# A change to a kernel

A Trainium2 kernel in Tile. Each change is traced through the code before it is run; then its result is given, and at the end why.

## The inputs

From the reference program:

~~~python
D_MODEL = 1024
BATCH = 1
SEQ = 1024
DEPTH = 1
DEC_BATCH = 8
DEC_SEQ = 8
PAST_LEN = 8192
PAGE_SIZE = 128
D_MIX = D_MODEL
A_HEADS = 4
A_WIDTH = D_MIX // 4
A_HEAD_DIM = A_WIDTH // A_HEADS
CHUNK = 128
B_WIDTH = D_MIX // 4
CONV_B = 3
C_WIDTH = D_MIX // 2
SSM_HEAD_DIM = 64
SSM_HEADS = C_WIDTH // SSM_HEAD_DIM
SSM_GROUPS = 2
SSM_HPG = SSM_HEADS // SSM_GROUPS
D_STATE = 128
CONV_C = 4
SSD_CHUNK = 128
SSM_CONV_DIM = C_WIDTH + 2 * SSM_GROUPS * D_STATE
D_FF = 4 * D_MODEL
EPS = 1e-5
D_IN = 2 * A_WIDTH + 3 * B_WIDTH + C_WIDTH + SSM_CONV_DIM + SSM_HEADS
kernel_name = "hybrid_chunkmlp_shortconv_ssd_decoder_step"
_drawn_inputs = setup_inputs
def setup_inputs(seed: int = 0) -> dict:
    key = jax.random.key(seed)
    ks = jax.random.split(key, 24)
    nrm = lambda k, shape, s: jax.random.normal(k, shape, jnp.float32) * s
    dt0 = jnp.exp(jax.random.uniform(ks[10], (DEPTH, SSM_HEADS), jnp.float32)
                  * (np.log(0.1) - np.log(0.001)) + np.log(0.001))
    return {
        "x_prompt": nrm(ks[0], (BATCH, SEQ, D_MODEL), 1.0),
        "x_sample": nrm(ks[1], (DEC_BATCH, DEC_SEQ, D_MODEL), 1.0),
        "state_conv": nrm(ks[2], (DEPTH, DEC_BATCH, CONV_B - 1, B_WIDTH), 0.5),
        "state_ssm_conv": nrm(ks[3], (DEPTH, DEC_BATCH, CONV_C - 1, SSM_CONV_DIM), 1.0),
        "state_ssm": nrm(ks[4], (DEPTH, DEC_BATCH, SSM_HEADS, SSM_HEAD_DIM, D_STATE), 0.1),
        "norm1": 1.0 + nrm(ks[5], (DEPTH, D_MODEL), 0.02),
        "w_in": nrm(ks[6], (DEPTH, D_MODEL, D_IN), D_MODEL ** -0.5),
        "w_s": nrm(ks[7], (DEPTH, A_HEADS, CHUNK, CHUNK), CHUNK ** -0.5),
        "b_s": nrm(ks[8], (DEPTH, A_HEADS, CHUNK), 0.1),
        "conv_w": nrm(ks[9], (DEPTH, CONV_B, B_WIDTH), CONV_B ** -0.5),
        "ssm_conv_w": nrm(ks[11], (DEPTH, CONV_C, SSM_CONV_DIM), CONV_C ** -0.5),
        "ssm_conv_b": nrm(ks[12], (DEPTH, SSM_CONV_DIM), 0.02),
        "dt_bias": dt0 + jnp.log(-jnp.expm1(-dt0)),
        "a_log": jnp.log(jax.random.uniform(ks[13], (DEPTH, SSM_HEADS), jnp.float32, 1.0, 16.0)),
        "d_skip": 1.0 + nrm(ks[14], (DEPTH, SSM_HEADS), 0.02),
        "ssm_norm": 1.0 + nrm(ks[15], (DEPTH, C_WIDTH), 0.02),
        "w_out": nrm(ks[16], (DEPTH, D_MIX, D_MODEL), D_MIX ** -0.5),
        "norm2": 1.0 + nrm(ks[17], (DEPTH, D_MODEL), 0.02),
        "w_ff1": nrm(ks[18], (DEPTH, D_MODEL, D_FF), D_MODEL ** -0.5),
        "w_ff2": nrm(ks[19], (DEPTH, D_FF, D_MODEL), D_FF ** -0.5),
        "final_norm": 1.0 + nrm(ks[20], (D_MODEL,), 0.02),
    }
def setup_inputs(seed=0):
    import zlib
    import numpy as np
    out = dict(_drawn_inputs(seed))
    spreads = {}
    factors = {'d_skip': 5.107, 'ssm_norm': 4.669, 'norm2': 3.635, 'final_norm': 8.776, 'b_s': 5.525}
    for name, (base, spread) in spreads.items():
        noise = np.random.default_rng([zlib.crc32(name.encode()), seed]).standard_normal(out[name].shape)
        drawn = base * np.exp(spread * noise) if base else spread * noise
        out[name] = __import__('jax').numpy.asarray(drawn.astype(out[name].dtype))
    for name, factor in factors.items():
        out[name] = (out[name] * factor).astype(out[name].dtype)
    return out
~~~

## The kernel

This version passes the check below. Parts that the changes do not touch are left out, as marked.

~~~python
import itertools
from contextlib import ExitStack
import concourse.bass as bass
import concourse.tile as tile
from concourse import mybir
F32 = mybir.dt.float32
F32R = mybir.dt.float32r
BF16 = mybir.dt.bfloat16
AF = mybir.ActivationFunctionType
ALU = mybir.AluOpType
PSUM = bass.MemoryType.PSUM
DRAM = bass.MemoryType.DRAM
P = 128
D = 1024
KT = D // P
SEQ = 1024
NB = 8
NJ = 8
TS = NB * NJ
T = SEQ + TS
L = 128
NC = SEQ // L
H = 8
HD = 64
NF = 32
EPS = 1e-5
CH = ((0, 364), (364, 364), (728, 360))
NH = T // 2
NQ = NH // 2
FB = 4
NFB = NF // FB
# ... lines 32 to 37 left out
NT = 4
NW = NQ // NT
NR = 32
PCOLS = {}
def _layout():
    o = 0
    for name, n in (("g1", 8), ("wdt", 64), ("eps", 1), ("ones", 128), ("dtb", 8), ("alog", 8), ("sconvw", 32),
                    ("sconvb", 8), ("ident", 128), ("tri", 128), ("btri", 64), ("btrid", 64),
                    ("bones", 64), ("bmask", 8), ("mask4", 4), ("cmask", 120), ("eye64", 64), ("eye2", 8), ("sst", 192),
                    ("convw", 6), ("cst", 32), ("dskip", 4), ("g2", 8), ("gf", 8), ("snorm", 4),
                    ("bs", 4), ("bss", 4), ("wst", 512), ("wsst", 256)):
        PCOLS[name] = (o, n)
        o += n
    return o
PC = _layout()
PC_A = PCOLS["eps"][0] + 1
PC_B = PCOLS["convw"][0]
PC_W = PCOLS["wst"][0]
HC = (0, 256, 1024)
N_WARM = 8
F_BG, F_CG, F_HB, F_Z, F_XS, F_B, F_C = 4, 6, 8, 10, 14, 18, 20
F_U, F_V = 0, 2
W_IN_ORDER = (F_B, F_B + 1, F_C, F_C + 1, F_XS, F_XS + 1, F_XS + 2, F_XS + 3, F_CG, F_HB, F_BG, F_CG + 1,
              F_HB + 1, F_BG + 1, F_Z, F_Z + 1, F_Z + 2, F_Z + 3, F_V, F_V + 1, F_U, F_U + 1)
def body(nc, tc, I, O):
    ctx = ExitStack()
    V, S, G, PE, SY = nc.vector, nc.scalar, nc.gpsimd, nc.tensor, nc.sync
    const = ctx.enter_context(tc.tile_pool(name="const", bufs=1))
    wstp = ctx.enter_context(tc.tile_pool(name="wstp", bufs=2))
    whlp = ctx.enter_context(tc.tile_pool(name="whlp", bufs=2))
    bigp = ctx.enter_context(tc.tile_pool(name="bigp", bufs=1))
    midp = ctx.enter_context(tc.tile_pool(name="midp", bufs=8))
    statp = ctx.enter_context(tc.tile_pool(name="statp", bufs=1))
    dram = ctx.enter_context(tc.tile_pool(name="dram", bufs=1, space=DRAM))
    cp = const.tile([P, PC_W], F32, name="cp")
    big = bigp.tile([P, KT * 2 * T], F32R, name="big")
    def C(name):
        o, n = PCOLS[name]
        return cp[:, o:o + n]
    def load_w(src):
        st = wstp.tile([P, 1024], F32, name="wst")
        SY.dma_start(out=st, in_=src)
        return st
    def split_w(st, cuts=(0, 1024), pool=None):
        w = (pool or whlp).tile([P, 2, 1024], F32R, name="whl")
        for a, b in zip(cuts, cuts[1:]):
            S.copy(out=w[:, 0, a:b], in_=st[:, a:b])
            V.tensor_tensor(out=w[:, 1, a:b], in0=st[:, a:b], in1=w[:, 0, a:b].bitcast(F32),
                            op=ALU.subtract)
        return w
    w_plan = [I["w_in"][f] for f in W_IN_ORDER] + [I["w_out"][f] for f in range(KT)] * 2
    w_st, w_sp = {}, {}
    w_pos = [0]
    def w_load(i):
        if i < len(w_plan) and i not in w_st:
            w_st[i] = load_w(w_plan[i])
    def w_split(i):
        if i < len(w_plan) and i not in w_sp:
            w_sp[i] = split_w(w_st[i], HC if i == 0 else (0, 1024))
    def next_w():
        i = w_pos[0]
        w_pos[0] += 1
        w_load(i)
        w_split(i)
        w_load(i + 1)
        w_split(i + 1)
        w_load(i + 2)
        return w_sp[i]
    def mm3(ps, w, k, xt, c0, n, start, stop):
        hi, lo = w[:, 0, k * P:(k + 1) * P], w[:, 1, k * P:(k + 1) * P]
        xh, xl = xt[:, 0, c0:c0 + n], xt[:, 1, c0:c0 + n]
        PE.matmul(ps[:, :n], hi, xh, start=start, stop=False)
        PE.matmul(ps[:, :n], lo, xh, start=False, stop=False)
        PE.matmul(ps[:, :n], hi, xl, start=False, stop=stop)
    def gemm_units(w, xts, ks, evac, hooks=(), first=None):
        for c, (c0, n) in enumerate(CH):
            ps = first if first is not None and c == 0 else gp.tile([P, 512], F32, name="gps", tag="g")
            for i, k in enumerate(ks):
                mm3(ps, w, k, xts[k], c0, n, i == 0, i == len(ks) - 1)
            if c < len(hooks):
                hooks[c]()
            evac(c, ps)
            yield
    def gemm(w, xts, ks, evac, hooks=(), first=None):
        for _ in gemm_units(w, xts, ks, evac, hooks, first):
            pass
    def gemm_k_outer(w, xts, ks, evac):
        pss = [gp.tile([P, 512], F32, name="gps", tag="g") for _ in CH]
        for i, k in enumerate(ks):
            for ps, (c0, n) in zip(pss, CH):
                mm3(ps, w, k, xts[k], c0, n, i == 0, i == len(ks) - 1)
        for c, ps in enumerate(pss):
            evac(c, ps)
    def rms_scale(psums, tp, ttag, ss, dst, nfeat, parts=True):
        if parts:
            hi = tp.tile([P, T], F32R, name="rhi", tag=ttag)
            lo = tp.tile([P, T], F32R, name="rlo", tag=ttag)
            S.copy(out=hi, in_=ss)
            V.tensor_tensor(out=lo, in0=ss, in1=hi.bitcast(F32), op=ALU.subtract)
            for ps, (c0, n) in zip(psums, CH):
                PE.matmul(ps[:, :n], ones, hi[:, c0:c0 + n], start=True, stop=False)
                PE.matmul(ps[:, :n], ones, lo[:, c0:c0 + n], start=False, stop=True)
        v = tp.tile([P, T], F32, name="rv", tag=ttag)
        t = tp.tile([P, T], F32, name="rt", tag=ttag)
        for ps, (c0, n) in zip(psums, CH):
            if not parts:
                PE.matmul(ps[:, :n], C("ones"), ss[:, c0:c0 + n], start=True, stop=True)
            S.activation(out=t[:, c0:c0 + n], in_=ps[:, :n], func=AF.Ln, bias=C("eps"),
                         scale=1.0 / nfeat)
            V.tensor_scalar(out=v[:, c0:c0 + n], in0=ps[:, :n], scalar1=1.0 / nfeat, scalar2=EPS,
                            op0=ALU.mult, op1=ALU.add)
        S.activation(out=dst, in_=t, func=AF.Exp, scale=-0.5)
        for c0, n in CH:
            cs = slice(c0, c0 + n)
            V.tensor_tensor(out=t[:, cs], in0=dst[:, cs], in1=dst[:, cs], op=ALU.mult)
            V.scalar_tensor_tensor(out=t[:, cs], in0=t[:, cs], scalar=-0.5, in1=v[:, cs],
                                   op0=ALU.mult, op1=ALU.mult)
            V.scalar_tensor_tensor(out=dst[:, cs], in0=t[:, cs], scalar=1.5, in1=dst[:, cs],
                                   op0=ALU.add, op1=ALU.mult)
    p1 = ExitStack()
    tmpp = p1.enter_context(tc.tile_pool(name="tmpp", bufs=2))
    cbp = p1.enter_context(tc.tile_pool(name="cbp", bufs=2))
    catp = p1.enter_context(tc.tile_pool(name="catp", bufs=2))
    sml = p1.enter_context(tc.tile_pool(name="sml", bufs=1))
    pps = ExitStack()
    gp = pps.enter_context(tc.tile_pool(name="gp", bufs=3, space=PSUM))
    ap = pps.enter_context(tc.tile_pool(name="ap", bufs=5, space=PSUM))
    ones = const.tile([P, P], F32R, name="onesr")
    def aslots():
        return [ap.tile([P, 512], F32, name="aps", tag="a") for _ in CH]
    ss = statp.tile([P, T], F32, name="ss")
    rstd = statp.tile([P, T], F32, name="rstd")
    wdt = sml.tile([P, KT, 32], F32, name="wdt")
    G.memset(wdt, 0.0)
    warm = tmpp.tile([P, 512], BF16, name="warm", tag="t")
    G.memset(warm, 0.0)
    wps = ap.tile([P, 512], F32, name="aps", tag="a")
    for i in range(N_WARM):
        PE.matmul(wps, warm[:, :P], warm, start=i == 0, stop=i == N_WARM - 1)
    xg = []
    xts = []
    for k in range(KT):
        xt = midp.tile([P, 1112], F32, name="xt", tag="mid")
        xts.append(xt)
        if k == 0:
            SY.dma_start(out=xt[:, :364], in_=I["xT"][k][:, :364])
            S.dma_start(out=cp[:, :PC_A], in_=I["cpack"][:, :PC_A])
            st0 = w_st[0] = wstp.tile([P, 1024], F32, name="wst")
# ... lines 186 to 194 left out
    def square(k):
        xt = xts[k][:, :T]
        S.activation(out=ss if k == 0 else xt, in_=xt, func=AF.Square)
    def add_square(k):
        if k > 0:
            V.tensor_tensor(out=ss, in0=ss, in1=xts[k][:, :T], op=ALU.add)
    V.tensor_tensor(out=wdt[:, :, 0:8], in0=C("wdt").rearrange("p (k m) -> p k m", m=8),
                    in1=C("g1").unsqueeze(2).broadcast_to([P, KT, 8]), op=ALU.mult)
    psd = ap.tile([P, 512], F32, name="aps", tag="a")
    DTQ = SEQ // 4
    def dt_products(k):
        parts = [(j, 0, DTQ, j * DTQ) for j in range(4)] + [(j, DTQ, 32, SEQ + 32 * j) for j in range(2)]
        for j, o, n, t in parts:
            PE.matmul(psd[32 * j:32 * j + 32, o:o + n], wdt[:, k], xts[k][:, t:t + n],
                      start=k == 0 and o == 0, stop=k == KT - 1, skip_group_check=True)
    for k in range(KT):
        xt = xts[k]
        dt_products(k)
        b = big[:, k * 2 * T:(k + 1) * 2 * T].rearrange("p (h t) -> p h t", h=2)
        g = C("g1")[:, k:k + 1]
        for a, e in (((0, 364), (364, T)) if k == 0 else ((0, T),)):
            if k > 2:
                S.activation(out=b[:, 0, a:e], in_=xt[:, a:e], func=AF.Identity, scale=g)
            else:
                V.tensor_scalar(out=b[:, 0, a:e], in0=xt[:, a:e], scalar1=g, scalar2=None, op0=ALU.mult)
        if k == 0:
            w_split(0)
        V.scalar_tensor_tensor(out=b[:, 1], in0=xt[:, :T], scalar=g, in1=b[:, 0].bitcast(F32),
                               op0=ALU.mult, op1=ALU.subtract)
        if k:
            square(k - 1)
        if k > 2:
            add_square(k - 2)
        xg.append(b)
    w_split(1)
    square(KT - 1)
    add_square(KT - 2)
    add_square(KT - 1)
    def evac_mul(c, ps, dst, rhs=None):
        rhs = rstd if rhs is None else rhs
        c0, n = CH[c]
        V.tensor_tensor(out=dst[:, c0:c0 + n], in0=ps[:, :n], in1=rhs[:, c0:c0 + n], op=ALU.mult)
    def pad_parts(buf, pad, src, c):
        c0, n = CH[c]
        if c < 2:
            return [(buf[:, pad + c0:pad + c0 + n], src[:, :n], lambda a: a[:, c0:c0 + n])]
        m, w = SEQ - c0, NJ + pad
        sb = buf[:, pad + SEQ:pad + SEQ + NB * w].rearrange("p (b w) -> p b w", w=w)
        rows = lambda a: a.rearrange("p (b w) -> p b w", w=NJ)
        return [(buf[:, pad + c0:pad + SEQ], src[:, :m], lambda a: a[:, c0:SEQ]),
                (sb[:, :, pad:], rows(src[:, m:n]), lambda a: rows(a[:, SEQ:T]))]
    def evac_pad(c, ps, buf, pad, rhs=None):
        rhs = rstd if rhs is None else rhs
        for o, i, tok in pad_parts(buf, pad, ps, c):
            V.tensor_tensor(out=o, in0=i, in1=tok(rhs), op=ALU.mult)
    S.copy(out=ones, in_=C("ones"))
    stC = sml.tile([P, 8, 27], F32, name="stC")
    xcS = sml.tile([P, 8, TS], F32, name="xcS")
    mids = {}
    def conv_c(i, buf):
        sb = buf[:, 3 + SEQ:].rearrange("p (b w) -> p b w", w=11)
        G.tensor_copy(out=stC[:, i, 0:3], in_=buf[:, SEQ:SEQ + 3])
        G.tensor_copy(out=stC[:, i, 3:27].rearrange("p (b w) -> p b w", w=3), in_=sb[:, :, 8:11])
        o = midp.tile([P, 1112], F32, name="xc", tag="mid")
        w = C("sconvw")[:, i * 4:i * 4 + 4]
        S.activation(out=o, in_=buf[:, 0:1112], func=AF.Identity, scale=w[:, 0:1],
                     bias=C("sconvb")[:, i:i + 1])
        for k in range(1, 4):
            V.scalar_tensor_tensor(out=o, in0=buf[:, k:k + 1112], scalar=w[:, k:k + 1], in1=o,
                                   op0=ALU.mult, op1=ALU.add)
        S.activation(out=o, in_=o, func=AF.Silu)
        G.tensor_copy(out=xcS[:, i].rearrange("p (b w) -> p b w", w=NJ),
                      in_=o[:, 1024:1112].rearrange("p (b w) -> p b w", w=11)[:, :, 3:11])
        mids[i] = o
    def new_buf(pad, prev):
        w = NJ + pad
        buf = cbp.tile([P, 1115], F32, name="cb", tag="cb")
        G.memset(buf[:, 0:pad], 0.0)
        G.tensor_copy(out=buf[:, pad + SEQ:pad + SEQ + NB * w].rearrange("p (b w) -> p b w", w=w)[:, :, 0:pad],
                      in_=prev.rearrange("p (b w) -> p b w", w=pad))
        return buf
    def proj_c(i, hooks=()):
        buf = new_buf(3, C("sst")[:, i * 24:(i + 1) * 24])
        gemm(next_w(), xg, range(KT), lambda c, ps: evac_pad(c, ps, buf, 3), hooks)
        conv_c(i, buf)
    ps0 = [gp.tile([P, 512], F32, name="gps", tag="g") for _ in CH]
    w0 = next_w()
    for k in range(KT):
        for h in range(2):
            for ps, (c0, n) in zip(ps0, CH):
                PE.matmul(ps[:, :n], w0[:, 0, k * P:(k + 1) * P], xg[k][:, h, c0:c0 + n],
                          start=k == 0 and h == 0, stop=k == KT - 1 and h == 1)
            if h == 0:
                for ps, (c0, n) in zip(ps0, CH):
                    PE.matmul(ps[:, :n], w0[:, 1, k * P:(k + 1) * P], xg[k][:, 0, c0:c0 + n],
                              start=False, stop=False)
    buf = new_buf(3, C("sst")[:, 4 * 24:5 * 24])
    for c in range(3):
        for o, i, tok in pad_parts(buf, 3, ps0[c], c):
            S.copy(out=o, in_=i)
    dtT = tmpp.tile([P, T], F32, name="dtT", tag="t")[:, :DTQ + 32]
    S.copy(out=dtT[:, :DTQ], in_=psd[:, :DTQ])
    S.copy(out=dtT[:64, DTQ:], in_=psd[:64, DTQ:DTQ + 32])
    buf5 = new_buf(3, C("sst")[:, 5 * 24:6 * 24])
    gemm(next_w(), xg, range(KT), lambda c, ps: evac_pad(c, ps, buf5, 3),
         first=ap.tile([P, 512], F32, name="aps", tag="a"), hooks=[lambda: rms_scale(aslots(), catp, "yb", ss, rstd, D, False)])
    for c in range(3):
        for o, i, tok in pad_parts(buf, 3, ps0[c], c):
            V.tensor_tensor(out=o, in0=o, in1=tok(rstd), op=ALU.mult)
    conv_c(4, buf)
    for j in range(4):
        r = slice(32 * j, 32 * j + 32)
        V.tensor_tensor(out=dtT[r, :DTQ], in0=dtT[r, :DTQ], in1=rstd[r, j * DTQ:(j + 1) * DTQ], op=ALU.mult)
        if j < 2:
            V.tensor_tensor(out=dtT[r, DTQ:], in0=dtT[r, DTQ:], in1=rstd[r, SEQ + 32 * j:SEQ + 32 * j + 32],
                            op=ALU.mult)
    conv_c(5, buf5)
    xb = sml.tile([P, 9, 8], F32, name="xb")
    ee = sml.tile([P, 9, 8], F32, name="ee")
    e2 = sml.tile([P, 9, 8], F32, name="e2")
    s2 = sml.tile([P, 9, 8], F32, name="s2")
    dt = sml.tile([P, 9, 8], F32, name="dt")
    av = sml.tile([P, 9, 8], F32, name="av")
    na = sml.tile([P, 8], F32, name="na")
    dpv = []
    def dt_tokens(cs):
        if not dpv:
            dps = ap.tile([P, 512], F32, name="aps", tag="a")
            dpv.append(dps[:, :72].rearrange("p (c h) -> p c h", h=8))
        for c in cs:
            if c < NC:
                o = 32 * (c // 2)
# ... lines 327 to 332 left out
    def softplus():
# ... lines 334 to 336 left out
        V.tensor_tensor(out=xb[:, 0:NC], in0=dpv[0][:, 0:NC], in1=bias8, op=ALU.add)
        V.tensor_tensor(out=xb[:TS, NC], in0=dpv[0][:TS, NC], in1=C("dtb")[:TS], op=ALU.add)
        S.activation(out=ee, in_=xb, func=AF.Abs)
        S.activation(out=ee, in_=ee, func=AF.Exp, scale=-1.0)
        V.tensor_scalar(out=e2, in0=ee, scalar1=2.0, scalar2=None, op0=ALU.add)
        V.reciprocal(out=e2, in_=e2)
        V.tensor_tensor(out=ee, in0=ee, in1=e2, op=ALU.mult)
        V.tensor_tensor(out=s2, in0=ee, in1=ee, op=ALU.mult)
        V.tensor_scalar(out=e2, in0=s2, scalar1=2.0 / 17, scalar2=2.0 / 15, op0=ALU.mult, op1=ALU.add)
        for q in (13, 11, 9, 7, 5, 3, 1):
            V.tensor_tensor(out=e2, in0=e2, in1=s2, op=ALU.mult)
            V.tensor_scalar(out=e2, in0=e2, scalar1=2.0 / q, scalar2=None, op0=ALU.add)
        V.tensor_tensor(out=e2, in0=e2, in1=ee, op=ALU.mult)
        V.scalar_tensor_tensor(out=dt, in0=xb, scalar=0.0, in1=e2, op0=ALU.max, op1=ALU.add)
        S.activation(out=na, in_=C("alog"), func=AF.Exp)
        V.tensor_scalar(out=na, in0=na, scalar1=-1.0, scalar2=None, op0=ALU.mult)
        V.tensor_tensor(out=av, in0=dt, in1=na.unsqueeze(1).broadcast_to([P, 9, 8]), op=ALU.mult)
    asm = sml.tile([TS, NB, 8], F32, name="asm")
    cum = sml.tile([P, 64], F32, name="cum")
    cumS = sml.tile([P, 8], F32, name="cumS")
    cumT = sml.tile([64, L], F32, name="cumT")
    cumTS = sml.tile([8, TS], F32, name="cumTS")
    scr = dram.tile([64, L], F32, name="scr")
    scrS = dram.tile([8, TS], F32, name="scrS")
    ecum = sml.tile([P, 64], F32, name="ecum")
    ecumS = sml.tile([P, 8], F32, name="ecumS")
    cd = sml.tile([P, 64], F32, name="cd")
    cdS = sml.tile([P, NB, 8], F32, name="cdS")
    dend = sml.tile([P, 64], F32, name="dend")
    dendS = sml.tile([TS, 8], F32, name="dendS")
    def cumsums():
        aP = av[:, 0:NC].rearrange("p c h -> p (c h)")
        aS = av[:TS, NC]
        V.tensor_tensor(out=asm, in0=aS.unsqueeze(1).broadcast_to([TS, NB, 8]),
                        in1=C("bmask")[:TS].unsqueeze(2).broadcast_to([TS, NB, 8]), op=ALU.mult)
        cps = ap.tile([P, 512], F32, name="aps", tag="a")
# ... lines 373 to 380 left out
        V.tensor_copy(out=cumT, in_=cps[:64, 256:384])
        V.tensor_copy(out=cumTS, in_=cps[:8, 384:448])
        V.tensor_copy(out=cum, in_=cps[:, 0:64])
        V.tensor_copy(out=cumS, in_=cps[:, 192:200])
        SY.dma_start(out=scr, in_=cumT)
        SY.dma_start(out=scrS, in_=cumTS)
        V.tensor_tensor(out=dend, in0=cps[:, 64:128], in1=cum, op=ALU.subtract)
        V.tensor_tensor(out=dendS, in0=cps[:TS, 200:208], in1=cumS[:TS], op=ALU.subtract)
# ... lines 389 to 393 left out
        S.activation(out=cdS, in_=cps[:, 128:192].rearrange("p (b h) -> p b h", h=8), func=AF.Exp)
    for i, hooks in ((6, [lambda: dt_tokens((0, 1, 2)), lambda: dt_tokens((3, 4, 5)), softplus]), (7, ()), (0, ()), (1, [cumsums]), (2, ()), (3, ())):
        proj_c(i, hooks)
    S.dma_start(out=O["stC"], in_=stC)
    stB = sml.tile([P, 2, 18], F32, name="stB")
    catB = []
    V.tensor_tensor(out=ss, in0=rstd, in1=rstd, op=ALU.mult)
    def proj_b(i):
        cg = tmpp.tile([P, T], F32, name="cg", tag="t")
        yield from gemm_units(next_w(), xg, range(KT),
                              lambda c, ps: evac_mul(c, ps, cg, ss))
        buf = new_buf(2, C("cst")[:, i * 16:(i + 1) * 16])
        yield from gemm_units(next_w(), xg, range(KT),
                              lambda c, ps: evac_pad(c, ps, buf, 2, cg))
        sb = buf[:, 2 + SEQ:2 + SEQ + 80].rearrange("p (b w) -> p b w", w=10)
        G.tensor_copy(out=stB[:, i, 0:2], in_=buf[:, SEQ:SEQ + 2])
        G.tensor_copy(out=stB[:, i, 2:18].rearrange("p (b w) -> p b w", w=2), in_=sb[:, :, 8:10])
        y = catp.tile([P, T], F32, name="yb", tag="yb")
        yield from gemm_units(next_w(), xg, range(KT),
                              lambda c, ps: evac_mul(c, ps, y))
        cv = cbp.tile([P, 1115], F32, name="cv", tag="cb")
        w = C("convw")[:, i * 3:i * 3 + 3]
        W = 1104
        S.activation(out=cv[:, :W], in_=buf[:, 0:W], func=AF.Identity, scale=w[:, 0:1])
        for k in range(1, 3):
            V.scalar_tensor_tensor(out=cv[:, :W], in0=buf[:, k:k + W], scalar=w[:, k:k + 1],
                                   in1=cv[:, :W], op0=ALU.mult, op1=ALU.add)
        V.tensor_tensor(out=y[:, :SEQ], in0=y[:, :SEQ], in1=cv[:, :SEQ], op=ALU.mult)
        V.tensor_tensor(out=y[:, SEQ:].rearrange("p (b w) -> p b w", w=NJ),
                        in0=y[:, SEQ:].rearrange("p (b w) -> p b w", w=NJ),
                        in1=cv[:, SEQ:SEQ + 80].rearrange("p (b w) -> p b w", w=10)[:, :, 2:10],
                        op=ALU.mult)
        catB.append(y)
    p2 = ExitStack()
    ssd = p2.enter_context(tc.tile_pool(name="ssd", bufs=2))
    hT = ssd.tile([P, 512], F32, name="hT", bufs=1)
    ident = C("ident")
    def hp(a):
        return a.rearrange("p (h e) -> p h e", e=HD)
    def bc(a, n):
        return a.unsqueeze(2).broadcast_to([a.shape[0], a.shape[1], n])
    def ssd_front(n, xsrc, bsrc, csrc, dtc, dendc, cumc, dec, mask):
        xps = ap.tile([P, 512], F32, name="aps", tag="a")
        for i in range(4):
            PE.transpose(xps[:n, i * P:(i + 1) * P], xsrc(i), ident)
        bps = ap.tile([P, 512], F32, name="aps", tag="a")
# ... lines 440 to 442 left out
        xdt = ssd.tile([P, 512], F32, name="xdt", tag="xdt")
        V.tensor_tensor(out=hp(xdt)[:n], in0=hp(xps)[:n], in1=bc(dtc, HD), op=ALU.mult)
        xw = ssd.tile([P, 512], F32, name="xw", tag="xw")
        V.tensor_tensor(out=hp(xw)[:n], in0=hp(xdt)[:n], in1=bc(dendc, HD), op=ALU.mult)
        bt = ssd.tile([P, 256], F32, name="bt", tag="bt")
        S.copy(out=bt[:n], in_=bps[:n, 0:256])
        cbm = ssd.tile([P, 2 * L], F32, name="cbm", bufs=1)
        V.tensor_tensor(out=cbm[:n, :2 * n].rearrange("p (g t) -> p g t", t=n),
                        in0=bps[:n, 256:256 + 2 * n].rearrange("p (g t) -> p g t", t=n),
                        in1=mask.unsqueeze(1).broadcast_to([n, 2, n]), op=ALU.mult)
# ... lines 453 to 460 left out
    def ssd_y(n, dec, xdt):
        yps = ap.tile([P, 512], F32, name="aps", tag="a")
        for h in range(H):
            PE.matmul(yps[:n, h * HD:(h + 1) * HD], dec[:, h], xdt[:n, h * HD:(h + 1) * HD],
                      start=True, stop=True)
        return yps
    def ssd_back(n, yt, xsrc, dst):
        tps = ap.tile([P, 512], F32, name="aps", tag="a")
        for i in range(4):
            PE.matmul(tps[:, i * n:(i + 1) * n], yt[:, i * P:(i + 1) * P], C("eye64"), start=True, stop=True)
        for i in range(4):
            V.scalar_tensor_tensor(out=dst(i), in0=xsrc(i), scalar=C("dskip")[:, i:i + 1],
                                   in1=tps[:, i * n:(i + 1) * n], op0=ALU.mult, op1=ALU.add)
    def stages_chunk(c):
# ... lines 475 to 477 left out
        def front():
            dec = ssd.tile([P, 8, L], F32, name="dec", tag="dec")
            SY.dma_start(out=dec.rearrange("p h t -> p (h t)"),
                         in_=scr[hs].rearrange("h t -> (h t)").partition_broadcast(P))
            if c:
                cd_ = st["c"] = ssd.tile([P, 8, L], F32, name="cdec", tag="cdec")
                S.activation(out=cd_, in_=dec, func=AF.Exp)
                for g in range(2):
                    e = cd_[:, 4 * g:4 * g + 4]
                    V.tensor_tensor(out=e, in0=e, in1=mids[6 + g][:, tk].unsqueeze(1).broadcast_to([P, 4, L]),
                                    op=ALU.mult)
            st["f"] = ssd_front(L, lambda i: mids[i][:, tk], lambda g: mids[4 + g][:, tk],
                                lambda g: mids[6 + g][:, tk], dt[:, c], dend[:, hs], cum[:, hs],
                                dec, C("tri"))
        def middle():
            xw, bt, dec, xdt = st["f"]
            yps = ap.tile([P, 512], F32, name="aps", tag="a")
            terms = [(xdt, dec)] + ([(hT, st["c"])] if c else [])
            for i in range(4):
                for n, (w, m) in enumerate(terms):
                    for hh in range(2):
                        h = 2 * i + hh
                        PE.matmul(yps[hh * HD:(hh + 1) * HD, i * L:(i + 1) * L], w[:, h * HD:(h + 1) * HD], m[:, h],
                                  start=i == 0 and n == 0, stop=n == len(terms) - 1, skip_group_check=True)
            sps = ap.tile([P, 512], F32, name="aps", tag="a")
            for g in range(2):
# ... lines 504 to 517 left out
    def stages_sample():
        st = {}
        def front():
            dec = ssd.tile([P, 8, L], F32, name="dec", tag="dec")[:TS, :, :TS]
            SY.dma_start(out=dec, in_=scrS.rearrange("h t -> (h t)").partition_broadcast(TS).rearrange(
                "p (h t) -> p h t", t=TS))
            xw, bt, _, xdt = ssd_front(TS, lambda i: xcS[:, i], lambda g: xcS[:, 4 + g],
                                       lambda g: xcS[:, 6 + g], dt[:TS, NC], dendS, cumS[:TS], dec,
                                       C("btri")[:TS])
            yps = ssd_y(TS, dec, xdt)
            yt = ssd.tile([TS, 512], F32, name="ytS", bufs=1)
            S.copy(out=yt, in_=yps[:TS])
            bx = ssd.tile([P, 2, 768], F32R, name="bx", bufs=1)
            for src, n, tag, div, o in ((bt, 256, "xw", 1, 0), (xw, 512, "hh", 2, 256)):
                hl = ssd.tile([P, 2, n], F32R, name="hl", tag=tag, bufs=2 if tag == "xw" else 1)[:TS]
# ... lines 533 to 539 left out
            ch = ssd.tile([P, 2, 2, TS], F32R, name="ch", bufs=1)
# ... lines 541 to 543 left out
        def batch(b):
            def run():
                if b == 0:
                    st["o"] = ap.tile([P, 512], F32, name="aps", tag="a")
                ops = st["o"]
                h0 = ssd.tile([P, 512], F32, name="h0", tag="h0", bufs=2)
                SY.dma_start(out=h0, in_=I["h0"][b])
                hh = ssd.tile([P, 2, 512], F32R, name="hh", tag="hh", bufs=1)
                S.copy(out=hh[:, 0], in_=h0)
                G.tensor_tensor(out=hh[:, 1], in0=h0, in1=hh[:, 0].bitcast(F32), op=ALU.subtract)
                cm = ssd.tile([P, 2, 2 * TS], F32R, name="cm", bufs=1)
# ... lines 555 to 558 left out
                for g in range(2):
                    e = slice(g * 256, (g + 1) * 256)
                    PE.matmul(ops[:, e], cm[:, g], hh[:, 0, e], start=b == 0 and g == 0, stop=False,
                              skip_group_check=True)
                    PE.matmul(ops[:TS, e], cm[:, g, :TS], hh[:, 1, e], start=False,
                              stop=b == NB - 1 and g == 1, skip_group_check=True)
                q = b // 4
                bm = ssd.tile([P, 256], F32R, name="bm", bufs=1)
                V.tensor_scalar(out=bm, in0=st["bx"][:, q, :256].bitcast(F32), scalar1=C("mask4")[:, b % 4:b % 4 + 1],
                                scalar2=None, op0=ALU.mult)
                sps = ap.tile([P, 512], F32, name="aps", tag="a")
                for g in range(2):
# ... lines 571 to 576 left out
        def back():
            yo = ssd.tile([P, 512], F32, name="yo", tag="xdt")
            V.tensor_tensor(out=hp(yo), in0=hp(st["o"]), in1=bc(ecumS, HD), op=ALU.mult)
            V.tensor_tensor(out=yo[:TS], in0=yo[:TS], in1=st["yt"], op=ALU.add)
            ssd_back(TS, yo, lambda i: xcS[:, i], lambda i: mids[i][:, SEQ:T])
        return [front] + [batch(b) for b in range(NB)] + [back]
    cs = [stages_chunk(c) for c in range(NC)]
    sm = stages_sample()
    order = [sm[0], cs[0][0], cs[1][0]]
    for c in range(NC):
        order.append(cs[c][1])
        order.append(sm[c + 1])
        if c + 2 < NC:
            order.append(cs[c + 2][0])
    order.append(sm[-1])
    zs = []
    def proj_z(i):
        z = tmpp.tile([P, T], F32, name="z", tag="t")
        yield from gemm_units(next_w(), xg, range(KT),
                              lambda c, ps: evac_mul(c, ps, z))
        S.activation(out=z, in_=z, func=AF.Silu)
        zs.append(z)
    def gate(i):
        y = mids[i][:, :T]
        V.tensor_tensor(out=y, in0=y, in1=zs[i], op=ALU.mult)
        if i == 0:
            S.activation(out=ss, in_=y, func=AF.Square)
        else:
            sq = tmpp.tile([P, T], F32, name="sq", tag="t")
            S.activation(out=sq, in_=y, func=AF.Square)
            V.tensor_tensor(out=ss, in0=ss, in1=sq, op=ALU.add)
    def chain(*gens):
        for g in gens:
            yield from g
# ... lines 611 to 627 left out
    am = p3.enter_context(tc.tile_pool(name="am", bufs=1))
    rstc = am.tile([P, T], F32, name="rstc")
    def norm_c():
        rms_scale(aslots(), tmpp, "t", ss, rstc, 512)
        for i in range(4):
            y = mids[i][:, :T]
            V.scalar_tensor_tensor(out=y, in0=y, scalar=C("snorm")[:, i:i + 1], in1=rstc,
                                   op0=ALU.mult, op1=ALU.mult)
    cw = am.tile([P, PC - PC_W], F32, name="cw")
    SY.dma_start(out=cw, in_=I["cpack"][:, PC_W:])
    wm = am.tile([P, 4, L], F32, name="wm")
    V.tensor_tensor(out=wm, in0=cw[:, :4 * L].rearrange("p (h t) -> p h t", t=L),
                    in1=C("tri").unsqueeze(1).broadcast_to([P, 4, L]), op=ALU.mult)
    wms = am.tile([TS, 4, TS], F32, name="wms")
    V.tensor_tensor(out=wms, in0=cw[:TS, 4 * L:].rearrange("p (h t) -> p h t", t=TS),
                    in1=C("btri")[:TS].unsqueeze(1).broadcast_to([TS, 4, TS]), op=ALU.mult)
    vt = am.tile([P, NC, 256], F32, name="vt")
    vts = am.tile([TS, 256], F32, name="vts")
    sT = am.tile([P, NC, 256], F32, name="sT")
    sTs = am.tile([TS, 256], F32, name="sTs")
    vs = []
    def proj_v(i, hooks):
        v = midp.tile([P, 1112], F32, name="v", tag="mid")
        gemm(next_w(), xg, range(KT), lambda c, ps: evac_mul(c, ps, v), hooks)
        S.activation(out=v[:, :T], in_=v[:, :T], func=AF.Gelu)
        vs.append(v)
    def turn(i):
        v = vs[i]
        for q in range(2):
            tps = ap.tile([P, 512], F32, name="aps", tag="a")
            for c in range(4):
                PE.transpose(tps[:, c * P:(c + 1) * P], v[:, (4 * q + c) * L:(4 * q + c + 1) * L], ident)
            S.copy(out=vt[:, 4 * q:4 * q + 4, i * P:(i + 1) * P],
                   in_=tps.rearrange("p (c e) -> p c e", e=P))
        tps = ap.tile([P, 512], F32, name="aps", tag="a")
        PE.transpose(tps[:TS, :P], v[:, SEQ:T], ident)
        S.copy(out=vts[:, i * P:(i + 1) * P], in_=tps[:TS, :P])
    def mix(i):
        for hh in range(2):
            h = 2 * i + hh
            es = slice(h * HD, (h + 1) * HD)
            mps = ap.tile([P, 512], F32, name="aps", tag="a")
# ... lines 670 to 673 left out
            mps = ap.tile([P, 512], F32, name="aps", tag="a")
            PE.matmul(mps[:TS, :HD], wms[:, h], vts[:, es], start=True, stop=True)
            S.activation(out=sTs[:, es], in_=mps[:TS, :HD], func=AF.Identity,
                         bias=C("bss")[:TS, h:h + 1])
    proj_v(0, [lambda: None] * 2 + [norm_c])
    proj_v(1, [lambda: None, lambda: turn(0), lambda: mix(0)])
    def half(t, k):
        o = (t * KT + k) * 2 * NH
        return big[:, o:o + 2 * NH].rearrange("p (h n) -> p h n", h=2)
    def split_cat(j, src):
        for t in range(2):
            b, s = half(t, j), src[:, t * NH:(t + 1) * NH]
            S.copy(out=b[:, 0], in_=s)
            V.tensor_tensor(out=b[:, 1], in0=s, in1=b[:, 0].bitcast(F32), op=ALU.subtract)
    us = []
    for i in range(2):
        u = midp.tile([P, 1112], F32, name="u", tag="mid")
        evac = lambda c, ps: evac_mul(c, ps, u)
        if i == 0:
            gemm(next_w(), xg, range(KT), evac, [lambda: None, lambda: turn(1), lambda: mix(1)])
            S.dma_start(out=O["v_p"], in_=vt[:, NC - 1])
            S.dma_start(out=O["v_s"], in_=vts)
        else:
            gemm_k_outer(next_w(), xg, range(KT), evac)
            for j, src in ((2, catB[0]), (3, catB[1]), (4, mids[0]), (5, mids[1]), (6, mids[2]),
                           (7, mids[3])):
                split_cat(j, src[:, :T])
        S.activation(out=u[:, :T], in_=u[:, :T], func=AF.Gelu)
        for q in range(2):
            tps = ap.tile([P, 512], F32, name="aps", tag="a")
# ... lines 704 to 707 left out
        tps = ap.tile([P, 512], F32, name="aps", tag="a")
        PE.transpose(tps[:, :TS], sTs[:, i * P:(i + 1) * P], ident[:TS, :TS])
        V.tensor_tensor(out=u[:, SEQ:T], in0=u[:, SEQ:T], in1=tps[:, :TS], op=ALU.mult)
        us.append(u)
    for i in range(2):
        split_cat(i, us[i][:, :T])
# ... lines 714 to 716 left out
    qp = p4.enter_context(tc.tile_pool(name="qp", bufs=12))
    wrp = p4.enter_context(tc.tile_pool(name="wrp", bufs=5))
    wh2 = p4.enter_context(tc.tile_pool(name="wh2", bufs=1))
    sm = p4.enter_context(tc.tile_pool(name="sm", bufs=1))
    xcd = dram.tile([7, P, 4 * 2 * NH], F32, name="xcd")
    def qtile(name, dtype=F32):
        return qp.tile([P, T], dtype, name=name, tag="q")
    S.activation(out=rstd[:, 0:1], in_=C("ones")[:, 0:1], func=AF.Sqrt)
    x1 = []
    def load_x1(f):
        xr = midp.tile([P, 1112], F32, name="x1", tag="mid")
        SY.dma_start(out=xr[:, :T], in_=I["xT"][f])
        x1.append(xr)
    load_x1(0)
    load_x1(1)
    korder = (2, 3, 4, 5, 6, 7, 0, 1)
    def proj_out(t, f):
        w = next_w()
        if t == 0 and f + 2 < KT:
            load_x1(f + 2)
        pss = [gp.tile([P, 512], F32, name="gps", tag="g") for _ in range(2)]
# ... lines 738 to 753 left out
    def token_sums(ps, parts, n):
        for h, a in enumerate(parts):
            for j in range(n):
                token_sum(ps, a, j, h == 0 and j == 0, h == len(parts) - 1 and j == n - 1)
    def token_sum(ps, a, j, start, stop):
        PE.matmul(ps[:NW, j * NR:(j + 1) * NR], a[:, j * NW:(j + 1) * NW], C("ones")[:, 0:NR], start=start, stop=stop,
                  skip_group_check=True)
    def token_rsqrt(ps, n):
        r = sm.tile([NW, 2 * NT], F32, name="rcr", tag="rcr", bufs=3)[:, :n]
        v, t, u = (ps[:NW, 2 * NT * (NR + k):][:, :n] for k in range(3))
        ps = ps[:NW, :n * NR].rearrange("p (n k) -> p n k", k=NR)[:, :, 0]
        S.activation(out=r, in_=ps, func=AF.Sqrt, bias=C("eps")[:NW], scale=1.0 / D)
        S.activation(out=v, in_=ps, func=AF.Identity, bias=C("eps")[:NW], scale=1.0 / D)
        V.reciprocal(out=r, in_=r)
        V.scalar_tensor_tensor(out=t, in0=r, scalar=-0.5, in1=v, op0=ALU.mult, op1=ALU.mult)
        V.tensor_tensor(out=u, in0=r, in1=t, op=ALU.mult)
        V.scalar_tensor_tensor(out=r, in0=u, scalar=1.5, in1=r, op0=ALU.add, op1=ALU.mult)
        return r
    def rsqrt_tokens(ps, parts, n):
        token_sums(ps, parts, n)
        return token_rsqrt(ps, n)
    def spread(bps, r):
        for j in range(r.shape[1]):
            PE.matmul(bps[:, j * NW:(j + 1) * NW], r[:, j:j + 1].broadcast_to([NW, P]), C("ident")[:NW, :NW],
                      start=True, stop=True)
    def two(a):
        return a.rearrange("p (c n) -> p c n", c=2)
    CQ = (slice(0, NQ), slice(NQ, NH))
    xq = {}
    def norm_quarter(b, t, r):
        xq[b, t] = [qtile("xq").rearrange("p (k n) -> p k n", k=2) for _ in range(2)]
        cs = slice(t * NH, (t + 1) * NH)
        for k in range(4):
            f = 4 * b + k
            V.scalar_tensor_tensor(out=two(xq[b, t][k // 2][:, k % 2]), in0=two(x1[f][:, cs]),
                                   scalar=C("g2")[:, f:f + 1], in1=r, op0=ALU.mult, op1=ALU.mult)
    def split(hi, lo, src, sign=1.0):
        if sign == 1.0:
            S.copy(out=hi, in_=src)
            V.tensor_tensor(out=lo, in0=src, in1=hi.bitcast(F32), op=ALU.subtract)
        else:
            S.activation(out=hi, in_=src, func=AF.Identity, scale=sign)
            V.scalar_tensor_tensor(out=lo, in0=src, scalar=sign, in1=hi.bitcast(F32),
                                   op0=ALU.mult, op1=ALU.subtract)
    XS = 4 * 2 * NH
    def xslot(n):
        o = n % 3 * XS
        return big[:, o:o + XS]
    def xview(n):
        return xslot(n).rearrange("p (k h n) -> p k h n", k=4, h=2)
    def form(j, x11, x12, x21, x22, op):
        if j == 6:
            op(ALU.subtract, x12, x22, x12)
            op(ALU.add, x11, x11, x12)
        elif j == 5:
            op(ALU.subtract, x11, x11, x22)
            return x11
        elif j == 4:
            op(ALU.subtract, x12, x11, x21)
            return x12
        return {1: x11, 2: x21, 3: x22, 6: x11, 7: x12}[j]
    def op(o, out, a, b):
        V.tensor_tensor(out=out, in0=a, in1=b, op=o)
    def first_operand(n):
        j = ORDER0[n]
        v = xview(n)
        for i in range(2):
            x11, x12, x21, x22 = (xq[q][i] if q in xq else None for q in ((0, 0), (0, 1), (1, 0), (1, 1)))
            src = form(j, x11, x12, x21, x22, op)
            d = v[:, 2 * i:2 * i + 2]
            split(d[:, :, 0], d[:, :, 1], src, -1.0 if j == 6 else 1.0)
        SY.dma_start(out=xcd[j - 1], in_=xslot(n).bitcast(F32))
    XSEQ = ORDER0 + ORDER1[2:] + ORDER1 * (NFB - 3) + LAST_ORDER1
    def load_operand(n):
        if 7 <= n < len(XSEQ):
            SY.dma_start(out=xslot(n).bitcast(F32), in_=xcd[XSEQ[n] - 1])
    raw, whl = {}, {}
    QS = {"11": 0, "12": 1, "21": 2, "22": 3}
    LAST2 = 14 * NFB - 7
    WSEQ = [0, 1, 14, 15, *range(2, 14), *range(16, 14 * NFB)]
    def ahead(n, k):
        i = WSEQ.index(n) + k
        if i < len(WSEQ):
            prep(WSEQ[i])
    def order(hb):
        if hb >= 2 * NFB - 2:
            return LAST_ORDER2 if hb % 2 else LAST_ORDER1
        return ORDER2 if hb % 2 else ORDER1 if hb else ORDER0
    def load_q(hb, q):
        if hb < 2 * NFB:
            pool, tag = (wrp, "wr") if q in ("11", "21") or hb == 0 else (wstp, "wst")
            t = raw[hb, q] = pool.tile([P, 1024], F32, name="wq", tag=tag)
            SY.dma_start(out=t, in_=I["w1" if hb % 2 == 0 else "w2"][hb // 2, QS[q]])
    def wsums(hb, s2=True):
        a11, a21, a22 = (raw[hb, q] for q in ("11", "21", "22"))
        if (hb, "s1") not in raw:
            s1 = raw[hb, "s1"] = wrp.tile([P, 1024], F32, name="ws", tag="wr")
# ... lines 851 to 858 left out
        V.tensor_tensor(out=raw[hb, "s2"], in0=a11, in1=s1, op=ALU.add)
    def wsum4(hb):
        if (hb, "s4") not in raw:
            raw[hb, "s4"] = qtile("ws")[:, :1024] if hb == 0 else raw[hb, "11"]
            V.tensor_tensor(out=raw[hb, "s4"], in0=raw[hb, "12"], in1=raw[hb, "s2"], op=ALU.add)
        return raw[hb, "s4"]
# ... lines 865 to 887 left out
        first, second = ("22", "12") if hb == 2 * NFB - 2 else ("12", "22")
# ... lines 889 to 893 left out
    def mm_tile(o, w, xv, ks, m, cs, start):
        for k in range(ks):
            hi, lo = (w[h][:, (m * ks + k) * P:(m * ks + k + 1) * P] for h in range(2))
            xh, xl = (xv[k][:, h, cs] for h in range(2))
            PE.matmul(o, hi, xh, start=start and k == 0, stop=False, skip_group_check=True)
            PE.matmul(o, lo, xh, start=False, stop=False, skip_group_check=True)
            PE.matmul(o, hi, xl, start=False, stop=k == ks - 1, skip_group_check=True)
# ... lines 901 to 904 left out
    for f in range(KT):
# ... lines 906 to 909 left out
        if f == 0:
            r0 = rsqrt_tokens(ap.tile([P, 512], F32, name="aps", tag="a"), [ss[:, :NH]], 2 * NT)
        elif f == 1:
            for c in range(2):
                ps = ap.tile([P, 512], F32, name="aps", tag="a")
# ... lines 915 to 924 left out
    ppb = p4.enter_context(tc.tile_pool(name="ppb", bufs=2, space=PSUM))
    ppa_stack = ExitStack()
    ppa = ppa_stack.enter_context(tc.tile_pool(name="ppa", bufs=2, space=PSUM))
    turns = itertools.cycle((ppa, ppb))
    def bank(pool=None):
        return (pool or next(turns)).tile([P, 2, 512], F32, name="ps", tag="ps")
    acc = []
    early, early_q = {}, []
    for q in ("11", "12"):
        early_q.append(wstp.tile([P, 1024], F32, name="wq", tag="wst"))
        SY.dma_start(out=early_q[-1], in_=I["w1"][1, QS[q]])
    def early_products():
        ps = [bank() for _ in range(2)]
# ... lines 938 to 950 left out
    def ff1(i):
# ... lines 952 to 955 left out
        def pair(name):
            t = qtile(name)
            return t.rearrange("p (m n) -> p m n", m=2)
        def copy_out(name, ps):
            t = f[name] = pair("f" + name)
            for m in range(2):
                if i == 1:
                    V.tensor_tensor(out=two(t[:, m]), in0=two(early["p1"][:, m]), in1=ps[m][:, :, :NQ], op=ALU.add)
                else:
                    S.copy(out=two(t[:, m]), in_=ps[m][:, :, :NQ])
        def add_in(name, ps):
            t = f[name]
            for m in range(2):
                V.tensor_tensor(out=two(t[:, m]), in0=two(t[:, m]), in1=ps[m][:, :, :NQ], op=ALU.add)
        def relu2(name, sign, dve=False):
            t = f[name]
            if dve:
                V.scalar_tensor_tensor(out=t, in0=t, scalar=0.0, in1=t, op0=ALU.max, op1=ALU.mult)
            else:
                S.activation(out=t, in_=t, func=AF.Relu, scale=sign)
                S.activation(out=t, in_=t, func=AF.Square)
# ... lines 977 to 1069 left out
    def row(a, t, m, cs=slice(0, NH)):
        return x1[4 * a + m][:, t * NH + cs.start:t * NH + cs.stop]
    def u2(m):
        return acc[m // 2][:, m % 2]
    def fslot(n):
        if n % 4 < 2:
            o = 3 * XS + n % 2 * (XS // 2)
            return fviews(o)
        return [qtile("fo", F32R).rearrange("p (h n) -> p h n", h=2) for _ in range(2)]
    def fviews(o):
        v = big[:, o:o + XS // 2].rearrange("p (k h n) -> p k h n", k=2, h=2)
        return [v[:, k] for k in range(2)] + [v]
    def ff2_operand(f, j, dst):
        src = form(j, *(f.get(q) for q in ("11", "12", "21", "22")), op)
        split_f(dst, src, slice(0, NH), -1.0 if j == 6 else 1.0)
    def operand(i, f, pos):
        if pos < 7 and pos not in f["fo"]:
            f["fo"][pos] = fslot(7 * i + pos)
            ff2_operand(f, order(2 * i + 1)[pos], f["fo"][pos])
    def split_f(dst, src, cs, sign):
        if len(dst) > 2:
            split(dst[2][:, :, 0, cs], dst[2][:, :, 1, cs], src, sign)
        else:
            for k in range(2):
                split(dst[k][:, 0, cs], dst[k][:, 1, cs], src[:, k], sign)
    INTO = {1: (0, 0, ALU.add), 7: (1, 1, ALU.subtract), 4: (1, 0, ALU.subtract), 2: (0, 0, ALU.add),
# ... lines 1096 to 1140 left out
    def ff2_last(f):
        fo = f["fo"]
        fo[6] = f["op22"]
        def last(pos):
            operand(NFB - 1, f, pos)
        def put(j, m, ps, cs):
            a, t, o = INTO[j]
            d = row(a, t, m, cs)
            if ps.shape[-1] != d.shape[-1]:
                d = two(d)
            op(o, d, d, ps)
# ... lines 1152 to 1165 left out
        ET = mybir.EngineType
        with tc.manual_schedule(engines={ET.PE, ET.DVE, ET.Activation, ET.Pool}):
            last_products(fo, put)
    def last_products(fo, put):
# ... lines 1170 to 1181 left out
        pq = p4.enter_context(tc.tile_pool(name="pq", bufs=4, space=PSUM))
        def one():
            return pq.tile([P, 512], F32, name="p1", tag="pc")
# ... lines 1185 to 1187 left out
        def tile(c, j, m):
            ps = ca[m][:, :NQ]
            mm_tile(ps, whl[LAST2 + LAST_ORDER2.index(j)], fo[LAST_ORDER2.index(j)], 2, m, CQ[c], j == 5)
            put(j, m, ps, CQ[c])
            square(2 + c, (m + 4 if j == 5 else m,))
# ... lines 1193 to 1240 left out
    HALF = {0: slice(0, NH), 2: slice(NH, NH + NQ), 3: slice(NH + NQ, T)}
    def width(ci):
        return HALF[ci].stop - HALF[ci].start
    def square(ci, fs):
        n = width(ci)
        per = T // n
        for f in fs:
            if f % per == 0:
                sqs[ci, f // per] = qtile("sq").rearrange("p (f n) -> p f n", n=n)
            S.activation(out=sqs[ci, f // per][:, f % per], in_=x1[f][:, HALF[ci]], func=AF.Square)
    def sq_of(ci, f):
        per = T // width(ci)
        return sqs[ci, f // per][:, f % per]
    def add_up(ci, fs):
        s = sums[ci] = ss[:, HALF[ci]]
        for f in fs:
            if f == 5:
                G.tensor_tensor(out=s, in0=sq_of(ci, 4), in1=sq_of(ci, 5), op=ALU.add)
            elif f not in (3, 4):
                G.tensor_tensor(out=s, in0=s, in1=sq_of(ci, f), op=ALU.add)
    def add_in(ci, f, g):
        V.tensor_tensor(out=sq_of(ci, f), in0=sq_of(ci, f), in1=sq_of(ci, g), op=ALU.add)
    def rms_mm(ci, ps):
        token_sums(ps, [sums[ci]] + [sq_of(ci, f) for f in ((2, 3) if ci == 3 else (3,))], NT)
    def spread_to(ci, ps):
        spread(ps, rs[ci])
        S.copy(out=rstd[:, HALF[ci]], in_=ps[:, :NQ])
        scs[ci] = rstd[:, HALF[ci]], ps[:, :NQ]
    def yo_of(ci, f):
        per = T // width(ci)
        if (ci, f // per) not in yos:
            yos[ci, f // per] = qtile("yo").rearrange("p (f n) -> p f n", f=per)
        return yos[ci, f // per][:, f % per]
    def weigh(ci, fs):
        for f in fs:
            S.activation(out=yo_of(ci, f), in_=x1[f][:, HALF[ci]], func=AF.Identity, scale=C("gf")[:, f:f + 1])
# ... lines 1277 to 1304 left out
_OUTS = {
# ... lines 1306 to 1308 left out
def _pack(np, v):
    f = np.float32
    cp = np.zeros((P, PC), f)
    def put(name, a, rows=P):
        o, n = PCOLS[name]
        cp[:rows, o:o + n] = np.asarray(a, f).reshape(rows, n)
    def feat(a):
        return a.reshape(-1, P).T
# ... lines 1317 to 1333 left out
    put("mask4", np.tile(blk[:32, :32:NJ], (4, 1)))
    put("cmask", np.kron(np.arange(15) == 7, np.ones((P, NJ), f)))
    put("eye64", np.tile(np.eye(TS, dtype=f), (2, 1)))
# ... lines 1337 to 1345 left out
    put("bss", np.tile(v["b_s"][0][:, :NJ].T, (NB, 1)), TS)
# ... lines 1347 to 1353 left out
def kernel(**inputs):
# ... lines 1355 to 1358 left out
    def tiles(w):
        k, m = w.shape
        return np.ascontiguousarray(
            w.reshape(k // P, P, m // P, P).transpose(2, 1, 0, 3).reshape(m // P, P, k))
# ... lines 1363 to 1375 left out
    I = {k: nc.dram_tensor(k, a.shape, F32, kind="ExternalInput").ap() for k, a in ins.items()}
    O = {k: nc.dram_tensor(k, s, F32, kind="ExternalOutput").ap() for k, s in _OUTS.items()}
# ... lines 1378 to 1397 left out
~~~

## The check

Each version is built for the chip and then run in the instruction-level simulator with its race detector on. The run must end, and the outputs must be finite and agree with the reference within bounds. A version can fail by a data race, a semaphore race, a deadlock, NaN or inf, wrong values, a read of memory that it has not written, or a refusal by the build. The simulator fills memory that was never written with NaN and refuses most reads of bytes that still belong to an earlier tile. Tile gives a tile its slot at its first write; tiles of one tag take their slots in the order in which the code first writes them, while other ready work may be reordered; a deadlock over slots is found when the kernel is built. The race detector takes semaphore waits and drains, with what follows from them, as order. Queue order serves between TensorE's matmuls and transposes, except in the row-tile case below; on another engine it does not order a compute instruction's write after an earlier compute instruction's read, whatever the distance. It also counts as data races, when nothing orders them, two engines on one PSUM bank and 32-partition quadrant, reads included; two matmuls from different row tiles of one tiling mode into one bank and quadrant; and two Pool instructions in which different Q7 cores both read or both write the same 16 partitions, the cores being counted from each operand's start partition. A wait on an engine's compute instruction covers its earlier compute instructions. Most reads of SBUF or PSUM bytes last written under another tensor's name are refused, padding included.

## Change 1, to the kernel above

~~~diff
--- before.py
+++ after.py
@@ -223,13 +223,11 @@
                                op0=ALU.mult, op1=ALU.subtract)
         if k:
             square(k - 1)
-        if k > 2:
-            add_square(k - 2)
         xg.append(b)
     w_split(1)
     square(KT - 1)
-    add_square(KT - 2)
-    add_square(KT - 1)
+    for k in range(KT):
+        add_square(k)
     def evac_mul(c, ps, dst, rhs=None):
         rhs = rstd if rhs is None else rhs
         c0, n = CH[c]
@@ -296,18 +294,23 @@
     S.copy(out=dtT[:, :DTQ], in_=psd[:, :DTQ])
     S.copy(out=dtT[:64, DTQ:], in_=psd[:64, DTQ:DTQ + 32])
     buf5 = new_buf(3, C("sst")[:, 5 * 24:6 * 24])
-    gemm(next_w(), xg, range(KT), lambda c, ps: evac_pad(c, ps, buf5, 3),
-         first=ap.tile([P, 512], F32, name="aps", tag="a"), hooks=[lambda: rms_scale(aslots(), catp, "yb", ss, rstd, D, False)])
-    for c in range(3):
-        for o, i, tok in pad_parts(buf, 3, ps0[c], c):
-            V.tensor_tensor(out=o, in0=o, in1=tok(rstd), op=ALU.mult)
-    conv_c(4, buf)
+    held = []
+    def evac_late(c, ps):
+        held.append((c, ps))
+        while c and held:
+            evac_pad(*held.pop(0), buf5, 3)
+    gemm(next_w(), xg, range(KT), evac_late, first=ap.tile([P, 512], F32, name="aps", tag="a"),
+         hooks=[lambda: None, lambda: rms_scale(aslots(), catp, "yb", ss, rstd, D, False)])
     for j in range(4):
         r = slice(32 * j, 32 * j + 32)
         V.tensor_tensor(out=dtT[r, :DTQ], in0=dtT[r, :DTQ], in1=rstd[r, j * DTQ:(j + 1) * DTQ], op=ALU.mult)
         if j < 2:
             V.tensor_tensor(out=dtT[r, DTQ:], in0=dtT[r, DTQ:], in1=rstd[r, SEQ + 32 * j:SEQ + 32 * j + 32],
                             op=ALU.mult)
+    for c in range(3):
+        for o, i, tok in pad_parts(buf, 3, ps0[c], c):
+            V.tensor_tensor(out=o, in0=o, in1=tok(rstd), op=ALU.mult)
+    conv_c(4, buf)
     conv_c(5, buf5)
     xb = sml.tile([P, 9, 8], F32, name="xb")
     ee = sml.tile([P, 9, 8], F32, name="ee")
~~~

### Trace

**Step 1. Hunks in order.**
- Hunk 1a removes `if k > 2: add_square(k - 2)` from the input loop. It touches `ss` and `xts[k]` (tag "mid").
- Hunk 1b replaces the two trailing adds with `for k in range(KT): add_square(k)`, touching the same buffers.
- Hunk 2a adds `held` and `evac_late`. They delay the evacuation of projection 5, chunk 0, touching the `first` bank (tag "a"), `buf5` (tag "cb") and `rstd`.
- Hunk 2b moves `rms_scale` from hook 0 to hook 1. It touches three "a" banks and two "yb" slots.
- Hunk 2c moves the `dtT` multiplies ahead of the `buf` multiplies and `conv_c(4, buf)`.

**Step 2. Is every square still added once, after it is made?**
- Before the change the loop adds 1 at k=3, 2 at k=4, up to 5 at k=7. Then 6 and 7 follow.
- After the change `add_square(0)` does nothing (`if k > 0`), and 1 to 7 are added in that order.
- `square(k - 1)` runs at k=1..7 for tiles 0..6, and `square(KT - 1)` handles tile 7. All of these stand before the new loop.
- `square(0)` writes `ss` itself, so the first add reads initialised data. The sum and its rounding order are unchanged.

**Step 3. Do the "mid" slots suffer from the later adds?**
- Eight `xt` tiles fill `bufs=8`. The ninth "mid" tile is `xc` in `conv_c(4, buf)`.
- `xts[0]` is last read by `square(0)`, `dt_products(0)` and the scaling into `big`. None of these depends on a later "mid" tile.
- `xts[1]`, which could serve `conv_c(5)`, is released by its add. That add needs only its square and `square(0)`, which writes `ss`.
- No ring forms. The in-place squares wait for the PE and Vector reads of `xt` through Tile's tracked dependencies, and those pairs stand in the same code order as before.

**Step 4. Vector queue near the adds.**
- `w_split(1)` now precedes all seven adds. It needs only the weight load and a "whl" slot; two slots exist, for weights 0 and 1.
- `next_w()` for w0 finds split 1 already made. `next_w()` for projection 5 has i=1 and calls `w_split(2)`, which needs the slot of weight 0.
- That slot is freed by the `ps0` matmuls. They read `w0` and `xg` and write three "g" banks. They need no `rstd` and no `ss`, so the split does not wait on anything behind it.

**Step 5. Evacuation by hand.** `CH` has three chunks and `hooks` has length 2.
- c=0: `ps` is `first`, the hook is `lambda: None`, and `evac_late(0)` appends. `while c and held` is false at c=0, so one entry is held.
- c=1: `ps` comes from `gp`. Hook 1 runs `rms_scale`, then `evac_late(1)` appends and pops (0, first) and (1, ps).
- c=2: no hook runs (`2 < 2` is false). The entry is appended and popped at once.
- `evac_pad(*held.pop(0), buf5, 3)` binds to `(c, ps, buf, pad)`, with `rhs` defaulting to `rstd`. `rstd` is written in the hook ahead of the first pop.
- All three chunks are evacuated exactly once.

**Step 6. Is `buf5` fully written before `conv_c(5, buf5)`?**
- `new_buf` writes columns 0:3 and the three pad columns of each of the 8 rows of width 11.
- Chunk 0 writes 3:367 and chunk 1 writes 367:731. Chunk 2 has m = 1024 − 728 = 296 and writes 731:1027, then 64 sample columns in `sb[:, :, 3:]`.
- The end is 3 + 1024 + 88 = 1115, the tile width. The largest read is k=3, columns 3:1115, so every byte is written under `buf5`.

**Step 7. "a" banks, five slots.**
- Order of first writes: `wps`, `psd`, `first`, three from `aslots()`, then `dps`.
- `wps` is finished after the warm matmuls. With `psd` and `first` live, the three `aslots` need three more banks, for a total of 5 with the `wps` bank reused.
- `first` is now held across `rms_scale`. It was also held there before, since its evacuation needed `rstd`.
- `psd` is also released by the two `S.copy` lines into `dtT`, so no sixth bank is demanded.

**Step 8. "g" banks, three slots.**
- `ps0` takes all three. Chunk 1 of projection 5 now sits on the PE queue ahead of the `rms_scale` matmuls, and it needs the bank of `ps0[0]`.
- Does that release wait on `rstd`? `S.copy(out=o, in_=i)` empties `ps0` into `buf` before the gemm. The later multiply uses `in0=o`, with `i` bound but never read. The release therefore does not involve `rstd`.
- Chunk 2 takes the bank of `ps0[1]` in the same way. Chunk 1's bank is released by its evacuation, whose producers on PE, Scalar and Vector all stand ahead.
- The first tile of `proj_c(6)` needs the third bank or a released one, and finds it.

**Step 9. Bank conflicts.**
- Chunk 1's matmuls write a "g" bank, while `first` and the `ones` products are in "a" banks. Two live tiles never share a bank.
- In `rms_scale`, Scalar `Ln` and Vector `tensor_scalar` read the same `ps` bank. Tile serialises a same-bank pair of two engines, and those lines did not move relative to each other.

**Step 10. Moved `dtT` multiplies.**
- They read `dtT`, written by the two `S.copy` lines under that name. Rows 0:128 are filled in columns :256, and rows :64 in the last 32. The `j < 2` branch touches rows 0:64 only.
- Both inputs start at the same partition 32·j, so the operands of one Vector instruction share a quadrant.
- The Trainium skill's Vector engine page says a same-engine read after write needs a wait. `rstd` to `dtT` is such a dependency, and Tile generates all semaphores here.
- `dt_tokens` reads `dtT` only in the hooks of projection 6, after both orders. Its body is partly left out, but its place is unchanged.

**Step 11. Remaining slots.**
- "cb": `buf` and `buf5` fill two slots. The next user is `proj_c(6)`, behind `conv_c(4, buf)` and `conv_c(5, buf5)`, whose order is kept.
- "yb": `v` and `t` fill two slots, and nothing else uses the tag until `proj_b`.
- "t": `warm` and `dtT` are unchanged.
- No tile grows, so a space sum is not needed.
- Names: `held` and `evac_late` are new. The added loop leaves `k` at 7, as the earlier loop did, and no printed closure reads that outer `k`.

**Step 12. Weighing.** The change only reorders work. The riskiest new access is the PE queue reaching chunk 1 of projection 5 before the norm's matmuls, together with the held read of `first`. The first is closed by `S.copy(out=o, in_=i)`, which frees `ps0` without `rstd`; the second by `while c and held`, which drains after hook 1. No printed line gives a fault, so the forecast is a pass.

Verdict before the run: it passes the check (chance of passing: 95 in 100).

### Result

The version passed the check. It also gave the right result on a Trainium2 chip.

## Why change 1 passed

A near version read memory that it had not written, or went out of bounds:

~~~text
RuntimeError: Attempt to read data for sbuf tensor rstd_97 (id: 10) accessed memory that's uninitialized
~~~

From that version to this one:

~~~diff
--- before.py
+++ after.py
@@ -295,6 +295,11 @@
     S.copy(out=dtT[:64, DTQ:], in_=psd[:64, DTQ:DTQ + 32])
     buf5 = new_buf(3, C("sst")[:, 5 * 24:6 * 24])
-    gemm(next_w(), xg, range(KT), lambda c, ps: evac_pad(c, ps, buf5, 3),
-         first=ap.tile([P, 512], F32, name="aps", tag="a"), hooks=[lambda: None, lambda: rms_scale(aslots(), catp, "yb", ss, rstd, D, False)])
+    held = []
+    def evac_late(c, ps):
+        held.append((c, ps))
+        while c and held:
+            evac_pad(*held.pop(0), buf5, 3)
+    gemm(next_w(), xg, range(KT), evac_late, first=ap.tile([P, 512], F32, name="aps", tag="a"),
+         hooks=[lambda: None, lambda: rms_scale(aslots(), catp, "yb", ss, rstd, D, False)])
     for j in range(4):
         r = slice(32 * j, 32 * j + 32)
~~~

In `gemm_units`, `hooks[c]()` runs just before `evac(c, ps)`. The change moves `rms_scale(..., rstd, D, False)` from hook 0 to hook 1, so chunk 0's evacuation point now comes before any write of `rstd`. `evac_pad` multiplies by `tok(rhs)` with `rhs = rstd`.

What keeps this right is `while c and held`. At c=0 the loop is false and `(0, first)` stays in `held`. At c=1 the hook writes `rstd`, then both held entries are evacuated. Chunk 2 is appended and evacuated at once. Every reader is therefore traced after its writer, and Tile can order the pair from its tile access history.

The near version had the same two hooks but the direct `lambda c, ps: evac_pad(c, ps, buf5, 3)`. Chunk 0 then read `rstd` with no earlier write in the code, and no dependency on the later one could help. The message names `rstd_97` as uninitialized; chunk 0's multiply is the reader, since it is the only read of `rstd` that the differing lines move from before its write to after it.

Holding `first` costs no extra bank: `psd`, `first` and three `aslots()` make five, with `wps` already finished. Chunk 1 can take a `ps0` bank because `S.copy(out=o, in_=i)` emptied it without using `rstd`.

The trace in hindsight. The forecast was right. Step 5 decided it: it ran the hook and evacuation order for all three chunks and found `rstd` written ahead of the first pop. Steps 7 and 8 closed the bank pressure that the delay could have caused, five "a" banks and `ps0` emptied by copies. Step 10 leaned on the place of `dt_tokens`, whose body is partly left out, and step 4 on a weight load not fully printed. The pass settles the doubts over slots and first reads in the simulator, and the separate chip run gave the right result too.

To carry over. When a producer is moved to a later hook of a chunked loop, list each chunk's evacuation in code order and check that none reads the produced tile before its first write; a deferred evacuation must drain only after that hook, once per chunk, within the pool's banks.
